# A change to a kernel

A Trainium2 kernel in Tile. Each change is traced through the code before it is run; then its result is given, and at the end why.

## The inputs

From the reference program:

~~~python
D_MODEL = 1024
BATCH = 1
SEQ = 2048
DEPTH = 1
DEC_BATCH = 8
DEC_SEQ = 1
PAST_LEN = 512
PAGE_SIZE = 128
D_MIX = D_MODEL
D_ATT = D_MIX // 2
D_CHK = D_MIX - D_ATT
HEAD_DIM = 64
N_HEADS = D_ATT // HEAD_DIM
CHUNK = 128
CH_GROUP = 128
N_GROUPS = D_CHK // CH_GROUP
Q_BLOCK = 128
EPS = 1e-6
SCALE = HEAD_DIM ** -0.5
SPLIT_IDX = (D_ATT, 2 * D_ATT, 3 * D_ATT, 3 * D_ATT + N_HEADS, 4 * D_ATT + N_HEADS,
             4 * D_ATT + N_HEADS + D_CHK, 4 * D_ATT + N_HEADS + 2 * D_CHK)
D_IN = 4 * D_ATT + N_HEADS + 3 * D_CHK
kernel_name = 'hymba_fox_chunk_gmlp_decode_step'
_drawn_inputs = setup_inputs
def setup_inputs(seed: int = 0) -> dict:
    key = jax.random.key(seed)
    ks = jax.random.split(key, 16)
    f32 = jnp.float32
    n_pages = PAST_LEN // PAGE_SIZE
    n_used = DEC_BATCH * n_pages
    n_phys = n_used + (n_used + 3) // 4
    nrm = jax.random.normal
    x_prompt = nrm(ks[0], (BATCH, SEQ, D_MODEL), f32)
    x_sample = nrm(ks[1], (DEC_BATCH, DEC_SEQ, D_MODEL), f32)
    cache_k = nrm(ks[2], (DEPTH, n_phys, PAGE_SIZE, N_HEADS, HEAD_DIM), f32)
    cache_v = nrm(ks[3], (DEPTH, n_phys, PAGE_SIZE, N_HEADS, HEAD_DIM), f32)
    cache_logf = jax.nn.log_sigmoid(3.0 + nrm(ks[4], (DEPTH, n_phys, PAGE_SIZE, N_HEADS), f32))
    page_table = jax.random.permutation(ks[5], n_phys)[:n_used].reshape(DEC_BATCH, n_pages).astype(jnp.int32)
    g_norm = 1.0 + 0.02 * nrm(ks[6], (DEPTH, D_MODEL), f32)
    w_in = nrm(ks[7], (DEPTH, D_MODEL, D_IN), f32) * D_MODEL ** -0.5
    b_f = 3.0 + 0.5 * nrm(ks[8], (DEPTH, N_HEADS), f32)
    g_q = 1.0 + 0.02 * nrm(ks[9], (DEPTH, HEAD_DIM), f32)
    g_k = 1.0 + 0.02 * nrm(ks[10], (DEPTH, HEAD_DIM), f32)
    g_v = 1.0 + 0.02 * nrm(ks[11], (DEPTH, D_CHK), f32)
    w_s = nrm(ks[12], (DEPTH, N_GROUPS, CHUNK, CHUNK), f32) * CHUNK ** -0.5
    b_s = 1.0 + 0.1 * nrm(ks[13], (DEPTH, N_GROUPS, CHUNK), f32)
    w_out = nrm(ks[14], (DEPTH, D_MIX, D_MODEL), f32) * D_MIX ** -0.5
    return {'x_prompt': x_prompt, 'x_sample': x_sample, 'cache_k': cache_k, 'cache_v': cache_v,
            'cache_logf': cache_logf, 'page_table': page_table, 'g_norm': g_norm, 'w_in': w_in,
            'b_f': b_f, 'g_q': g_q, 'g_k': g_k, 'g_v': g_v, 'w_s': w_s, 'b_s': b_s, 'w_out': w_out}
def setup_inputs(seed=0):
    import zlib
    import numpy as np
    out = dict(_drawn_inputs(seed))
    spreads = {}
    factors = {'cache_logf': 3.08, 'g_norm': 2.721, 'g_q': 25.047, 'g_v': 7.463}
    for name, (base, spread) in spreads.items():
        noise = np.random.default_rng([zlib.crc32(name.encode()), seed]).standard_normal(out[name].shape)
        drawn = base * np.exp(spread * noise) if base else spread * noise
        out[name] = __import__('jax').numpy.asarray(drawn.astype(out[name].dtype))
    for name, factor in factors.items():
        out[name] = (out[name] * factor).astype(out[name].dtype)
    return out
~~~

## The kernel

This version passes the check below. Parts that the changes do not touch are left out, as marked.

~~~python
from contextlib import ExitStack
import concourse.bass as bass
import concourse.tile as tile
from concourse import bass_utils, mybir
from concourse.masks import make_identity
from concourse._compat import with_exitstack
F32 = mybir.dt.float32
F32R = mybir.dt.float32r
BF16 = mybir.dt.bfloat16
I32 = mybir.dt.int32
AF = mybir.ActivationFunctionType
ALU = mybir.AluOpType
AX = mybir.AxisListType
PSUM = bass.MemoryType.PSUM
DRAM = bass.MemoryType.DRAM
P = 128
SEQ = 2048
D = 1024
KT = D // P
NT = SEQ // P
NH = 8
HD = 64
NG = 4
EPS = 1e-6
SCALE = HD ** -0.5
BIG = 1e30
DB = 8
NPG = 4
D_IN = 3592
OQ, OK, OV, OF = 0, 512, 1024, 1536
OZA, OU, OGV, OZC = 1544, 2056, 2568, 3080
NCP = 2
FILL = 0.42
LAG = 4600.0
AVLAG = 3
WK = 10
FGAP = 3000.0
NSC = 3
NTP = 2
NAV = 2
KB0 = (0, 4, 12, 24)
QCS = (0, 1, 2, 3)
POOLSUM = (1, 3)
MLEAD = 1.5
MOFF = 0.2
ACLAG = 4000.0
DEC = 10
@with_exitstack
def hymba_step(ctx, tc, x_prompt, x_sample, cache_k, cache_v, cache_logf, page_table, g_norm, w_in,
               b_f, g_q, g_k, g_v, w_s, b_s, w_out,
               y_prompt, y_sample, k_prompt, v_prompt, logf_prompt,
               k_sample, v_sample, logf_sample, gv_sample):
    nc = tc.nc
# ... lines 54 to 70 left out
    const = ctx.enter_context(tc.tile_pool(name="const", bufs=1))
    big = ctx.enter_context(tc.tile_pool(name="big", bufs=16))
    med = ctx.enter_context(tc.tile_pool(name="med", bufs=11))
    wk = ctx.enter_context(tc.tile_pool(name="wk", bufs=WK))
    sm = ctx.enter_context(tc.tile_pool(name="sm", bufs=12))
    dr = ctx.enter_context(tc.tile_pool(name="dr", bufs=1, space=DRAM))
    cnt = [0]
    def tname(t):
        cnt[0] += 1
        return f"{t}_{cnt[0]}"
    def s8(dt=F32, t="s8"):
        return big.tile([P, 2048], dt, tag="s8", name=tname(t))
    def s4(dt=F32, t="s4"):
        return med.tile([P, D], dt, tag="s4", name=tname(t))
    def raw2():
        return med.tile([P, 512], F32, tag="raw", bufs=3, name=tname("raw"))
    def s2(dt=F32, t="s2"):
        return wk.tile([P, 512], dt, tag="t2", name=tname(t))
    def small(n):
        return sm.tile([P, 8], F32, tag="sm", name=tname("sm"))[:, :n]
    pool_of = {}
    def bank(tag, n=512):
        pool, bufs = pool_of[tag]
        return pool.tile([P, n], F32, tag=tag, bufs=bufs, name=tname(tag))
    class Pe:
        clock = 0.0
        waiting = []
        given = 0
    def pe(ns):
        Pe.clock += ns
    def later(ns, fn):
        Pe.given += 1
        Pe.waiting.append((Pe.clock + ns, Pe.given, fn))
        Pe.waiting.sort(key=lambda w_: w_[:2])
    def pump(all_=False):
        while Pe.waiting and (all_ or Pe.waiting[0][0] <= Pe.clock):
            Pe.waiting.pop(0)[2]()
    def mm(out, lhsT, rhs, start, stop, ns):
        nc.tensor.matmul(out, lhsT, rhs, start=start, stop=stop)
        pe(ns)
    def transpose(out, in_, idn):
        nc.tensor.transpose(out, in_, idn)
        pe(109)
    ctx.enter_context(tc.manual_schedule(engines={mybir.EngineType.PE}))
    ident = const.tile([P, P], F32, name="ident")
    make_identity(nc, ident)
    identb = const.tile([P, P], BF16, name="identb")
# ... lines 118 to 122 left out
    maskb = const.tile([P, 2, P], BF16, name="maskb")
# ... lines 124 to 129 left out
    mhalf = const.tile([P, 8], F32, name="mhalf")
    nc.gpsimd.memset(mhalf, -0.5)
    zero1 = const.tile([P, 1], F32, name="zero1")
    nc.gpsimd.memset(zero1, 0.0)
    pt_sb = const.tile([1, DB * NPG], I32, name="pt_sb")
    nc.gpsimd.dma_start(pt_sb, page_table.rearrange("b n -> (b n)").unsqueeze(0))
    gT = const.tile([P, KT], F32, name="gT")
    nc.scalar.dma_start(gT, g_norm[0].rearrange("(k p) -> p k", p=P), allow_slow_non_contiguous=True)
    gqk = const.tile([P, 2, HD], F32, name="gqk")
# ... lines 139 to 141 left out
    bfb = const.tile([P, NH], F32, name="bfb")
    nc.gpsimd.dma_start(bfb, b_f[0].partition_broadcast(P))
    gvT = const.tile([P, NG], F32, name="gvT")
    nc.gpsimd.dma_start(gvT, g_v[0].rearrange("(g c) -> c g", g=NG), allow_slow_non_contiguous=True)
    bsb = const.tile([P, NG, P], F32, name="bsb")
    nc.gpsimd.dma_start(bsb.rearrange("p g t -> p (g t)"),
                        b_s[0].rearrange("g t -> (g t)").partition_broadcast(P))
    w00 = const.tile([DB, NG], F32, name="w00")
    nc.gpsimd.dma_start(w00, w_s[0][:, 0, 0].partition_broadcast(DB), allow_slow_non_contiguous=True)
    fz_all = const.tile([P, NT, NH], F32, name="fz_all")
    last = const.tile([NH, 4], F32, name="last")
    kbias = const.tile([P, NH, 40], F32, name="kbias")
    qref = const.tile([P, NH, 4], F32, name="qref")
    wst = s4(F32R, "wst").rearrange("s (g t) -> s g t", g=NG)
    hTs = const.tile([P, KT, 40], F32R, name="hTs")
    qk_hi = dr.tile([2 * 512, SEQ], F32, name="qk_hi")
    qk_lo = dr.tile([2 * 512, SEQ], F32, name="qk_lo")
    v_st = dr.tile([SEQ, NH, P], F32, name="v_st")
    mixT = dr.tile([512, SEQ], F32, name="mixT")
    mT = dr.tile([512, SEQ], F32, name="mT")
    zT = dr.tile([512, SEQ], F32, name="zT")
    aT = dr.tile([2, 512, SEQ], F32, name="aT")
    cT = dr.tile([NH, SEQ], F32, name="cT")
    rT = dr.tile([NH, SEQ], F32, name="rT")
    p_s = dr.tile([DB, D_IN], F32, name="p_s")
    q_s = dr.tile([DB, 512], F32, name="q_s")
    ones_d = dr.tile([2, SEQ], F32, name="ones_d")
    mrow = dr.tile([NH, 2, SEQ], F32, name="mrow")
    lastd = dr.tile([NH, 4], F32, name="lastd")
    tiny = dr.tile([3, DB, NH], F32, name="tiny")
    def rstd_of(ss, n, rows, inv_n):
        r = small(n)[:rows]
        nc.gpsimd.tensor_scalar(r, ss, inv_n, EPS, op0=ALU.mult, op1=ALU.add)
        nc.gpsimd.tensor_tensor(r, r, mhalf[:rows, :n], op=ALU.pow)
        return r
    def split(hi, lo, src, eng):
        if eng == "act":
            nc.scalar.copy(hi, src)
        else:
            nc.gpsimd.tensor_scalar(hi, src, 1.0, 0.0, op0=ALU.mult, op1=ALU.add)
        nc.vector.tensor_tensor(lo, src, hi.bitcast(F32), op=ALU.subtract)
    def split_weights(hi, lo, src, g, eng):
        if eng == "act":
            nc.scalar.activation(hi, src, AF.Copy, scale=g)
        else:
            nc.gpsimd.tensor_scalar(hi, src, g, 0.0, op0=ALU.mult, op1=ALU.add)
        nc.vector.scalar_tensor_tensor(lo, src, g, hi.bitcast(F32), op0=ALU.mult, op1=ALU.subtract)
    def log_sigmoid(out, z, rows, n):
# ... lines 190 to 202 left out
        nc.vector.scalar_tensor_tensor(out, z, 0.0, c, op0=ALU.min, op1=ALU.subtract)
    def load_unit(segs, raws=None):
        n = sum(m for _, m in segs)
        out = []
        for k in range(KT):
            if k % 2 == 0:
                hi, lo = (s4(F32R, t)[:, :2 * n].rearrange("p (k f) -> p k f", k=2) for t in ("wh", "wl"))
            raw = (raws[k] if raws else raw2())[:, :n]
            c0 = 0
            for (o, m) in segs:
                nc.sync.dma_start(raw[:, c0:c0 + m], w[k * P:(k + 1) * P, o:o + m])
                c0 += m
            split_weights(hi[:, k % 2], lo[:, k % 2], raw, gT[:, k:k + 1], "pool" if k % 2 else "act")
            out.append((hi[:, k % 2], lo[:, k % 2]))
        return out
    hT = []
    def norm_tile(xa, xv, rows=P):
        nc.sync.dma_start(xv, xa)
        junk = wk.tile([P, D], BF16, tag="t2", name=tname("junk"))[:rows]
        ss = small(1)[:rows]
        nc.scalar.activation(junk, xv, AF.Square, bias=zero1[:rows], accum_out=ss)
        r = rstd_of(ss, 1, rows, 1.0 / D)
        nc.vector.tensor_scalar(xv, xv, r, None, op0=ALU.mult)
        return xv
    xpair = {}
    def norm_prompt(i):
        if i < NT - 2:
            if i % 2 == 0:
                xpair[i // 2] = s8(t="xp")
            xv = xpair[i // 2][:, (i % 2) * D:(i % 2 + 1) * D]
        else:
            xv = s4(t="xt")
        return norm_tile(x[i * P:(i + 1) * P], xv)
# ... lines 236 to 239 left out
        hi, lo = hT[c]
# ... lines 241 to 248 left out
    def turn_sample(hv):
        pt = bank("tp")
        for k in range(KT):
            transpose(pt[:, k * DB:(k + 1) * DB], hv[:, k * P:(k + 1) * P], ident[:DB, :DB])
        p3 = pt[:, :KT * DB].rearrange("p (k t) -> p k t", k=KT)
        nc.vector.memset(hTs.bitcast(F32), 0.0)
        split(hTs[:, :, 0:DB], hTs[:, :, 32:32 + DB], p3, "act")
    def tok_products(unit, n, i):
        hi, lo = hT[i // 2]
        t = slice((i % 2) * P, (i % 2 + 1) * P)
        po = bank("acc")
        for k in range(KT):
            wh, wl = unit[k]
            mm(po[:, :n], hi[:, k, t], wh, k == 0, False, n * 0.422)
            mm(po[:, :n], hi[:, k, t], wl, False, False, n * 0.422)
            mm(po[:, :n], lo[:, k, t], wh, False, k == KT - 1, n * 0.422)
            pump()
        return po
    def sample_products(unit, n, segs):
        po = bank("acc")
        for k in range(KT):
            wh, wl = unit[k]
            mm(po[:40, :n], hTs[:, k], wh, k == 0, False, n * 0.422)
            mm(po[:40, :n], hTs[:, k], wl, False, k == KT - 1, n * 0.422)
            pump()
        t = s2()
        nc.scalar.copy(t[:DB, :n], po[32:32 + DB, :n])
        nc.vector.tensor_tensor(t[:DB, :n], t[:DB, :n], po[:DB, :n], op=ALU.add)
        c0 = 0
        for (o, m) in segs:
            nc.gpsimd.dma_start(p_s[:, o:o + m], t[:DB, c0:c0 + m])
            c0 += m
    def normed(src, n, width, rows=P):
        sq = s2(t="sq")[:rows, :n * width]
        nc.scalar.activation(sq, src, AF.Square, bias=zero1[:rows])
        ss = small(n)[:rows]
        nc.vector.tensor_reduce(ss, sq.rearrange("p (n d) -> p n d", n=n), axis=AX.X, op=ALU.add)
        r = rstd_of(ss, n, rows, 1.0 / width)
        o = s2(t="nrm")[:rows]
        ov = o[:, :n * width].rearrange("p (n d) -> p n d", n=n)
        nc.vector.tensor_tensor(ov, src.rearrange("p (n d) -> p n d", n=n),
                                r.unsqueeze(2).to_broadcast([rows, n, width]), op=ALU.mult)
        return o, ov
    def mul_g(ov, a, b, gap, width, rows=P):
        nc.vector.tensor_tensor(ov[:, a:b], ov[:, a:b], gap.unsqueeze(1).to_broadcast([rows, b - a, width]),
                                op=ALU.mult)
    def qkv_tile(u, unit, i):
        po = tok_products(unit, 392 if u == 3 else 384, i)
        t0 = i * P
        hs = list(range(6 * u, 6 * u + 6))
        nq = len([h for h in hs if h < 8])
        nk = len([h for h in hs if 8 <= h < 16])
        nv = len([h for h in hs if h >= 16])
        m = nq + nk
        if m:
            o, ov = normed(po[:, :m * HD], m, HD)
            if nq:
                mul_g(ov, 0, nq, gqk[:, 0], HD)
            if nk:
                mul_g(ov, nq, m, gqk[:, 1], HD)
                h0 = hs[nq] - 8
                nc.sync.dma_start(k_out[t0:t0 + P, h0 * HD:(h0 + nk) * HD], o[:, nq * HD:m * HD])
            cols = m * HD
            f0 = hs[0] * HD
            def turn():
                pt = bank("tp")
                for j in range(m // 2):
                    transpose(pt[:, j * P:(j + 1) * P], o[:, j * P:(j + 1) * P], ident)
                hi, lo = s2(F32R, "qkh")[:, :cols], s2(F32R, "qkl")[:, :cols]
                split(hi, lo, pt[:, :cols], "act")
                for src, dst in ((hi, qk_hi), (lo, qk_lo)):
                    nc.sync.dma_start(dst[f0:f0 + cols, t0:t0 + P].rearrange("(j p) t -> p j t", p=P),
                                      src.rearrange("p (j t) -> p j t", t=P).bitcast(F32))
            later(LAG, turn)
        if nv:
            c0 = m * HD
            h0 = hs[m] - 16
            vo = s2(t="vo")
            nc.scalar.copy(vo[:, :nv * HD], po[:, c0:c0 + nv * HD])
            nc.sync.dma_start(v_out[t0:t0 + P, h0 * HD:(h0 + nv) * HD], vo[:, :nv * HD])
            for a in range(0, nv, 4):
                b = min(nv, a + 4)
                sv = s2(F32R, "vs")[:, :(b - a) * P].rearrange("p (n e) -> p n e", e=P)
                pv = po[:, c0 + a * HD:c0 + b * HD].rearrange("p (n d) -> p n d", d=HD)
                split(sv[:, :, :HD], sv[:, :, HD:], pv, "act")
                nc.sync.dma_start(v_st[t0:t0 + P, h0 + a:h0 + b], sv.bitcast(F32))
        if u == 3:
            nc.vector.tensor_tensor(fz_all[:, i], po[:, 384:392], bfb, op=ALU.add)
# ... lines 337 to 339 left out
        hi, lo = s2(F32R, "gvh"), s2(F32R, "gvl")
# ... lines 341 to 358 left out
    def feat_steps(po, unit, f0, cp):
        for cc in range(2):
            hi, lo = hT[2 * cp + cc]
            pv = po[:, cc * 256:(cc + 1) * 256]
            for k in range(KT):
                wh, wl = unit[k]
                a, b = wh[:, f0:f0 + P], wl[:, f0:f0 + P]
                mm(pv, a, hi[:, k], k == 0, False, 109)
                mm(pv, a, lo[:, k], False, False, 109)
                mm(pv, b, hi[:, k], False, k == KT - 1, 109)
                yield 327
    def run_steps(g):
        for n, _ in enumerate(g):
            pump()
            if n % DEC == DEC - 1:
                next(dgen, None)
    def twice_silu(po):
        th, sz = s2(t="th"), s2(t="sz")
        nc.scalar.activation(th, po, AF.Tanh, bias=zero1, scale=0.5)
        nc.vector.scalar_tensor_tensor(sz, th, 1.0, po, op0=ALU.add, op1=ALU.mult)
        return sz
    def cols_of(t, f, cp):
        return t[f * P:(f + 1) * P, cp * 512:(cp + 1) * 512]
    def u_steps(unit, f0, f, cp, tag):
        mx = s2(t="mxu")
        nc.sync.dma_start(mx, cols_of(mixT, f, cp))
        po = bank(tag)
        yield from feat_steps(po, unit, f0, cp)
        nc.vector.scalar_tensor_tensor(mx, mx, 0.5, po, op0=ALU.mult, op1=ALU.mult)
        return mx
    def zc_steps(unit, f0, f, cp, tag, mx):
        po = bank(tag)
        yield from feat_steps(po, unit, f0, cp)
        sz = twice_silu(po)
        nc.gpsimd.tensor_tensor(mx, mx, sz, op=ALU.mult)
        nc.sync.dma_start(cols_of(mT, f, cp), mx)
    def za_steps(unit, f0, f, cp, tag):
        po = bank(tag)
        yield from feat_steps(po, unit, f0, cp)
        nc.sync.dma_start(cols_of(zT, f, cp), twice_silu(po))
    def uz_steps(uu, fu, uc, fc, f, cp, tag):
        mx = yield from u_steps(uu, fu, f, cp, tag)
        yield from zc_steps(uc, fc, f, cp, tag, mx)
    def gates():
        css = []
        on = s2(t="on")[:8]
        nc.vector.memset(on, 1.0)
        nc.sync.dma_start(ones_d.rearrange("r (n t) -> (r n) t", n=4), on)
        ones8 = s2(t="ones8")[:NH]
        nc.vector.memset(ones8, 1.0)
        lf = s2(t="lf")[:, :NT * NH]
        log_sigmoid(lf, fz_all.rearrange("p n h -> p (n h)"), P, NT * NH)
        lf3 = lf.rearrange("p (n h) -> p n h", h=NH)
        nc.sync.dma_start(lf_out.rearrange("(n p) h -> p n h", p=P), lf3, allow_slow_non_contiguous=True)
        def turn():
            for b in range(4):
                pt = bank("tp")
                for j in range(4):
                    transpose(pt[:NH, j * P:(j + 1) * P], lf3[:, 4 * b + j], ident)
                lT, cs = s2(t="lT")[:NH], s2(t="cs")[:NH]
                nc.scalar.copy(lT, pt[:NH])
                nc.vector.tensor_tensor_scan(cs, ones8, lT, 0.0 if b == 0 else last[:, b - 1:b],
                                             op0=ALU.mult, op1=ALU.add)
                nc.vector.tensor_copy(last[:, b:b + 1], cs[:, 511:512])
                nc.sync.dma_start(cT[:, b * 512:(b + 1) * 512], cs)
                css.append(cs)
            later(8000, turn_back)
        def turn_back():
            nc.sync.dma_start(lastd, last)
            nc.vector.memset(qref, 0.0)
            nc.sync.dma_start(qref[:, :, 1:4], lastd[:, 0:3].partition_broadcast(P),
                              allow_slow_non_contiguous=True)
            pt = bank("tp")
            for n in range(NT):
                transpose(pt[:, n * NH:(n + 1) * NH], css[n // 4][:, (n % 4) * P:(n % 4 + 1) * P], ident[:NH, :NH])
            cK = pt[:, :NT * NH].rearrange("p (n h) -> p h n", h=NH)
            for c in range(4):
                o, n = KB0[c], 4 * c + 4
                nc.vector.tensor_tensor(kbias[:, :, o:o + n], qref[:, :, c:c + 1].to_broadcast([P, NH, n]),
                                        cK[:, :, :n], op=ALU.subtract)
        later(8000, turn)
    B = DB
    BH = DB * NH
    am_s = dr.tile([B, D], F32, name="am_s")
    z_s = dr.tile([B, 512], F32, name="z_s")
    o_s = dr.tile([B, 512], F32, name="o_s")
    def silu2(z):
        th = s2(t="th")[:B]
        nc.scalar.activation(th, z, AF.Tanh, bias=zero1[:B], scale=0.5)
        nc.vector.scalar_tensor_tensor(th, th, 1.0, z, op0=ALU.add, op1=ALU.mult)
        return th
    def from_ps(o, n=512):
        t = s2(t="ps")[:B, :n]
        nc.sync.dma_start(t, p_s[:, o:o + n])
        return t
    def decode_gate():
        gvn, _ = normed(from_ps(OGV), NG, P, rows=B)
        gvb = s2(t="gvb")[:B]
        nc.sync.dma_start(gvb, g_v[0].partition_broadcast(B))
        nc.vector.tensor_tensor(gvn, gvn, gvb, op=ALU.mult)
        nc.sync.dma_start(gvs_out, gvn)
        m2 = s2(t="m2")[:B]
        m3 = m2.rearrange("p (g c) -> p g c", g=NG)
        nc.vector.tensor_tensor(m3, gvn.rearrange("p (g c) -> p g c", g=NG),
                                w00.unsqueeze(2).to_broadcast([B, NG, P]), op=ALU.mult)
        nc.vector.tensor_tensor(m3, m3, bsb[:B, :, 0:1].to_broadcast([B, NG, P]), op=ALU.add)
        nc.vector.scalar_tensor_tensor(m2, m2, 0.5, from_ps(OU), op0=ALU.mult, op1=ALU.mult)
        nc.vector.tensor_tensor(m2, m2, silu2(from_ps(OZC)), op=ALU.mult)
        nc.sync.dma_start(am_s[:, 512:], m2)
        nc.sync.dma_start(z_s, silu2(from_ps(OZA)))
    def decode_qk():
        nc.sync.dma_start(vs_out, p_s[:, OV:OV + 512])
        qk = []
        for (gi, o) in ((0, OQ), (1, OK)):
            t, ov = normed(from_ps(o), NH, HD, rows=B)
            mul_g(ov, 0, NH, gqk[:B, gi], HD, rows=B)
            qk.append(t)
        qn, kn = qk
        nc.sync.dma_start(ks_out, kn)
        nc.sync.dma_start(q_s, qn)
        t = s2(t="qk")[:B]
        nc.vector.tensor_tensor(t, qn, kn, op=ALU.mult)
        sself = small(NH)[:B]
        nc.vector.tensor_reduce(sself, t.rearrange("p (n d) -> p n d", n=NH), axis=AX.X, op=ALU.add)
        nc.sync.dma_start(tiny[1], sself)
        fz2 = from_ps(OF, NH)
        nc.vector.tensor_tensor(fz2, fz2, bfb[:B], op=ALU.add)
        lf2 = s2(t="lf2")[:B, :NH]
        log_sigmoid(lf2, fz2, B, NH)
        nc.sync.dma_start(lfs_out, lf2)
        nc.sync.dma_start(tiny[0], lf2)
    dmas = [None, None]
    def page_loads(b, g, jobs):
        prev = dmas.pop(0)
        at = pt_sb[0:1, b * NPG + g:b * NPG + g + 1]
        with (tc.issue_after(prev.ins) if prev is not None else ExitStack()):
            reg = nc.sync.value_load(at, min_val=0, max_val=n_phys - 1)
        for src, dst in jobs:
            ins = nc.sync.dma_start(dst, src[bass.ds(reg, 1)].rearrange("o p f -> (o p) f"))
        dmas.append(ins)
    def decode_attention():
# ... lines 500 to 516 left out
        pt = bank("tp")
# ... lines 518 to 521 left out
        pt = bank("tp")
# ... lines 523 to 542 left out
        pt = bank("tp")
# ... lines 544 to 546 left out
        onef, oner = keep[:, 768:776], const.tile([P, 8], F32R, name="oner")
# ... lines 548 to 566 left out
            def summed(b=b, hi=hi, lo=lo):
                po = bank("tp")
                mm(po[:8], oner, hi, True, False, 216)
                mm(po[:8], oner, lo, False, True, 216)
                t = s2(t="ob")[:1]
                nc.scalar.copy(t, po[:1])
                nc.sync.dma_start(o_s[b:b + 1], t)
# ... lines 574 to 589 left out
    def out_sample(am):
        pt = bank("tp")
        for k in range(KT):
            transpose(pt[:, k * B:(k + 1) * B], am[:, k * P:(k + 1) * P], ident[:B, :B])
        p3 = pt[:, :KT * B].rearrange("p (k t) -> p k t", k=KT)
        amT = s2(F32R, "amTs")[:, :KT * 40].rearrange("p (k t) -> p k t", k=KT)
        nc.vector.memset(amT.bitcast(F32), 0.0)
        split(amT[:, :, 0:B], amT[:, :, 32:32 + B], p3, "act")
        xys = s4(t="xys")[:B]
        nc.sync.dma_start(xys, xs)
        yield
        for f in range(2):
            po = bank("acc")
            for k in range(KT):
                wh, wl = (t[:, f * 512:(f + 1) * 512] for t in wo_hl[k])
                mm(po[:40], amT[:, k], wh, k == 0, False, 216)
                mm(po[:40], amT[:, k], wl, False, k == KT - 1, 216)
            t = s2(t="so")[:B]
            nc.scalar.copy(t, po[32:32 + B])
            nc.vector.tensor_tensor(t, t, po[:B], op=ALU.add)
            xf = xys[:, f * 512:(f + 1) * 512]
            nc.vector.tensor_tensor(xf, t, xf, op=ALU.add)
        nc.sync.dma_start(ys, xys)
    SEGS = [[(0, 384)], [(384, 384)], [(768, 384)], [(1152, 392)],
            [(OGV, 512)], [(OU, 256), (OZC, 256)], [(OU + 256, 256), (OZC + 256, 256)], [(OZA, 512)]]
    WID = [sum(m for _, m in s) for s in SEGS]
    order = [3, 0, 1, 2, 4, 5, 6, 7]
    dgen = decode_attention()
    with ExitStack() as p1:
        psa = p1.enter_context(tc.tile_pool(name="psa", bufs=2, space=PSUM, reuse_waits="tile"))
        pool_of.update(acc=(psa, 4), tp=(psa, 2), pm=(psa, 2))
        normd = {0: norm_prompt(0)}
        raws = [s8(t="wraw") for _ in range(2)]
        units = {order[0]: load_unit(SEGS[order[0]], [raws[k // 4][:, (k % 4) * 512:(k % 4 + 1) * 512]
                                                      for k in range(KT)])}
# ... lines 625 to 627 left out
        nc.gpsimd.dma_start(wsr3, w_s[0].rearrange("g t s -> t g s"))
        nc.gpsimd.affine_select(wsr3, wsr3, pattern=[[0, NG], [-1, P]], compare_op=ALU.is_ge, fill=0.0,
                                base=0, channel_multiplier=1)
        def mix_weights():
            wsp = bank("tp")
            for g in range(NG):
                transpose(wsp[:, g * P:(g + 1) * P], wsr[:, g * P:(g + 1) * P], ident)
            wsp3 = wsp.rearrange("s (g t) -> s g t", g=NG)
            split(wst[:, :, :P], wst[:, :, P:], wsp3, "act")
        for pos, u in enumerate(order):
            unit = units.pop(u)
            nxt = order[pos + 1] if pos + 1 < len(order) else None
            if u <= 4:
                for i in range(NT):
                    if pos == 0:
                        if i == 0:
                            turn_tile(0, normd.pop(0))
                        if i + 2 < NT:
                            normd[i + 2] = norm_prompt(i + 2)
                        elif i + 2 == NT:
                            normd["s"] = norm_tile(xs, s4(t="xt")[:DB], DB)
                        if i + 1 < NT:
                            turn_tile(i + 1, normd.pop(i + 1))
                        else:
                            turn_sample(normd.pop("s"))
                        if i == 3:
                            mix_weights()
                    if u <= 3:
                        qkv_tile(u, unit, i)
                    else:
                        gv_tile(unit, i)
                    if i == (NT - 1 if pos == 0 else 7) and nxt is not None:
                        units[nxt] = load_unit(SEGS[nxt])
                sample_products(unit, WID[u], SEGS[u])
                if u == 3:
                    gates()
                if u == 2:
                    decode_qk()
            else:
                sample_products(unit, WID[u], SEGS[u])
                for cp in range(NCP):
                    if u < 7:
                        for f in range(2):
                            run_steps(uz_steps(unit, f * P, unit, 256 + f * P, 2 * (u - 5) + f, cp, "acc"))
                    else:
                        for f in range(4):
                            run_steps(za_steps(unit, f * P, f, cp, "acc"))
                    if u == 7 and cp == 0:
                        decode_gate()
                    if cp == 1 and nxt is not None:
                        units[nxt] = load_unit(SEGS[nxt])
        pump(all_=True)
    p2 = ctx.enter_context(ExitStack())
    psb = p2.enter_context(tc.tile_pool(name="psb", bufs=1, space=PSUM, reuse_waits="tile"))
    pool_of.update(sc=(psb, NSC), tp=(psb, NTP), av=(psb, NAV), fl=(psb, 1))
    def fill_weights(o):
        hi, lo = (s4(F32R, t).rearrange("p (k f) -> p k f", k=KT) for t in ("fh", "fl"))
        for half in range(2):
            raw = raw2().rearrange("p (k f) -> p k f", k=4)
            nc.sync.dma_start(raw, w[half * 512:(half + 1) * 512, o:o + P].rearrange("(k p) f -> p k f", p=P))
            for k in range(4):
                kk = 4 * half + k
                nc.gpsimd.tensor_scalar(raw[:, k], raw[:, k], gT[:, kk:kk + 1], 0.0, op0=ALU.mult, op1=ALU.add)
            sl = slice(4 * half, 4 * half + 4)
            nc.gpsimd.tensor_scalar(hi[:, sl], raw, 1.0, 0.0, op0=ALU.mult, op1=ALU.add)
            nc.gpsimd.tensor_tensor(lo[:, sl], raw, hi[:, sl].bitcast(F32), op=ALU.subtract)
        return [(hi[:, k], lo[:, k]) for k in range(KT)]
    def filler():
        jobs = [(o + f * P, f) for f in range(4) for o in (OZA, OU, OZC)] if NCP < 4 else []
        nxt = fill_weights(jobs[0][0]) if jobs else None
        mxs = {}
        for n, (o, f) in enumerate(jobs):
            unit = nxt
            if n + 1 < len(jobs):
                nxt = fill_weights(jobs[n + 1][0])
            for cp in range(NCP, 4):
                if n % 3 == 0:
                    yield from za_steps(unit, 0, f, cp, "fl")
                elif n % 3 == 1:
                    mxs[cp] = yield from u_steps(unit, 0, f, cp, "fl")
                else:
                    yield from zc_steps(unit, 0, f, cp, "fl", mxs.pop(cp))
                yield 0
    fgen = filler()
    debt, hold = [0.0], [0.0]
    def fill(ns):
        debt[0] += ns
        while debt[0] > 0 and Pe.clock >= hold[0]:
            got = next(fgen, None)
            if got is None:
                return
            if got == 0:
                hold[0] = Pe.clock + FGAP
            debt[0] -= got
    def load_head(h):
        k1, nb, k2, vst = s8(F32R, "k1"), s8(t="nb"), s8(F32R, "k2"), s8(F32R, "vst")
        b = 512 + h * HD
        nc.sync.dma_start(k1[:HD].bitcast(F32), qk_hi[b:b + HD])
        nc.sync.dma_start(k1[HD:].bitcast(F32), qk_lo[b:b + HD])
        q1 = load_hi(h, 0)
        nc.sync.dma_start(nb, cT[h].partition_broadcast(P))
        nc.sync.dma_start(k2[:HD].bitcast(F32), qk_hi[b:b + HD])
        nc.sync.dma_start(k2[HD:HD + 2].bitcast(F32), ones_d)
        v3 = vst.rearrange("p (n e) -> p n e", e=P)
        nc.sync.dma_start(v3.bitcast(F32), v_st[:, h].rearrange("(n p) e -> p n e", p=P))
        return dict(h=h, k1=k1, k2=k2, nb=nb, vst=v3, q1=q1)
    def pieces(nk):
        n = (nk + 511) // 512
        if nk % n == 0 and (nk // n) % 2 == 0 and nk // n >= 256:
            return [(a * (nk // n), nk // n) for a in range(n)]
        return [(a * 512, min(512, nk - a * 512)) for a in range(n)]
    def load_queries(h, c):
        t = s4(F32R, "q2")
        a, cs = h * HD, slice(c * 512, (c + 1) * 512)
        nc.sync.dma_start(t[:HD, :512].bitcast(F32), qk_hi[a:a + HD, cs])
        nc.sync.dma_start(t[HD:, :512].bitcast(F32), qk_hi[a:a + HD, cs])
        nc.sync.dma_start(t[:HD, 512:].bitcast(F32), qk_lo[a:a + HD, cs])
        nc.sync.dma_start(t[HD:HD + 2, 512:].bitcast(F32), mrow[h, :, cs])
        return t
    def load_hi(h, c):
        t = s4(F32R, "q1")
        a, cs = h * HD, slice(c * 1024, (c + 1) * 1024)
        nc.sync.dma_start(t[:HD].bitcast(F32), qk_hi[a:a + HD, cs])
        nc.sync.dma_start(t[HD:].bitcast(F32), qk_hi[a:a + HD, cs])
        return t
    def maxima(hd):
        h = hd["h"]
        mn = sm.tile([P, NT], F32, tag="mn", bufs=2, name=tname("mn"))
        for c in range(2):
            q = hd["q1"]
            if c == 0:
                hd["q1"] = load_hi(h, 1)
            for i in range(8 * c, 8 * c + 8):
                part = small(4)
                cut = pieces((i + 1) * P)
                for n, (c0, m) in enumerate(cut):
                    sp = bank("tp")[:, :m]
                    end = n == len(cut) - 1
                    mm(sp, q[:, (i % 8) * P:(i % 8 + 1) * P], hd["k1"][:, c0:c0 + m], True, not end, max(m, 256) * 0.422)
                    if end:
                        mm(sp[:, m - P:], identb, maskb[:, 0], False, True, 56)
                    nc.vector.tensor_tensor_reduce(out=sp, in0=sp, in1=hd["nb"][:, c0:c0 + m], scale=1.0,
                                                   scalar=(3.0e38 if n == 0 else part[:, n - 1:n]),
                                                   op0=ALU.add, op1=ALU.min,
                                                   accum_out=mn[:, i:i + 1] if end else part[:, n:n + 1])
                    yield m * 0.422
        md = sm.tile([P, NT], F32, tag="md", bufs=2, name=tname("md"))
        mx = sm.tile([P, 2, NT], F32R, tag="mx", bufs=2, name=tname("mx"))
        nc.gpsimd.tensor_tensor(md.rearrange("p (c n) -> p c n", c=4), qref[:, h].unsqueeze(2).to_broadcast([P, 4, 4]),
                                mn.rearrange("p (c n) -> p c n", c=4), op=ALU.subtract)
        nc.gpsimd.tensor_scalar(mx[:, 0], md, 1.0, 0.0, op0=ALU.mult, op1=ALU.add)
        nc.gpsimd.tensor_tensor(mx[:, 1], md, mx[:, 0].bitcast(F32), op=ALU.subtract)
        def turn():
            pt = bank("tp")
            transpose(pt[:2 * NT, :P], mx.rearrange("p r n -> p (r n)").bitcast(F32), ident)
            t = s2(t="mt")[:2 * NT, :P]
            nc.scalar.copy(t, pt[:2 * NT, :P])
            nc.sync.dma_start(mrow[h].rearrange("r (n p) -> (r n) p", p=P), t)
        later(2500, turn)
    avq = []
    def run_av(keep):
        while len(avq) > keep:
            avq.pop(0)()
    due = {}
    def flush(slot, fn=None):
        if slot in due and fn in (None, due[slot]):
            due.pop(slot)()
    def values(hd):
        h = hd["h"]
        pump(all_=True)
        rs = sm.tile([P, NT], F32, tag="rs", bufs=2, name=tname("rs"))
        nxt = load_queries(h, QCS[0])
        for at, c in enumerate(QCS):
            q = nxt
            if at < 3:
                nxt = load_queries(h, QCS[at + 1])
            acc = aux[:, (at % 2) * 512:(at % 2 + 1) * 512]
            st = {}
            for kt in range(4 * c + 4):
                n0 = max(0, kt - 4 * c) * P
                ns = max(512 - n0, 256) * 0.422
                sp = bank("sc")
                ks = slice(kt * P, (kt + 1) * P)
                mm(sp[:, n0:], hd["k1"][:, ks], q[:, n0:512], True, False, ns)
                if kt >= 4 * c:
                    mm(sp[:, n0:n0 + P], identb, maskb[:, 1], False, False, 56)
                mm(sp[:, n0:], hd["k2"][:HD + 2, ks], q[:HD + 2, 512 + n0:], False, True, ns)
                if kt == 0:
                    flush(at % 2)
                p = acc if kt == 0 else s2(t="p")
                nc.scalar.activation(p[:, n0:], sp[:, n0:], AF.Exp, bias=kbias[:, h, KB0[c] + kt:KB0[c] + kt + 1], scale=-1.0)
                hi, lo = s2(F32R, "ph"), s2(F32R, "pl")
                split(hi[:, n0:], lo[:, n0:], p[:, n0:], "act")
                if kt > 0:
                    (nc.gpsimd if c in POOLSUM else nc.vector).tensor_tensor(acc[:, n0:], acc[:, n0:], p[:, n0:], op=ALU.add)
                def step(kt=kt, hi=hi, lo=lo, n0=n0, ns=ns, acc=acc, c=c, st=st, at=at):
                    if kt == 0:
                        st["av"] = bank("av")
                    av, fin = st["av"], kt == 4 * c + 3
                    mm(av[:, n0:], hd["vst"][:, kt], hi[:, n0:], kt == 0, False, ns)
                    mm(av[:, n0:], hd["vst"][:, kt], lo[:, n0:], False, fin, ns)
                    if fin:
                        t = s2(t="at")
                        nc.scalar.copy(t, av)
                        for e in range(2):
                            o = h * HD
                            nc.sync.dma_start(aT[e, o:o + HD, c * 512:(c + 1) * 512], t[e * HD:(e + 1) * HD])
                        def add_up():
                            pt = bank("tp")
                            for j in range(4):
                                transpose(pt[:, j * P:(j + 1) * P], acc[:, j * P:(j + 1) * P], ident)
                            nc.vector.tensor_reduce(rs[:, 4 * c:4 * c + 4], pt.rearrange("p (j k) -> p j k", j=4),
                                                    axis=AX.X, op=ALU.add)
                        due[at % 2] = add_up
                        later(ACLAG, lambda: flush(at % 2, add_up))
                avq.append(step)
                c0 = Pe.clock
                run_av(AVLAG)
                yield 2 * ns + Pe.clock - c0
        def done():
            nc.vector.reciprocal(rs, rs)
            pt = bank("tp")
            transpose(pt[:NT, :P], rs, ident)
            t = s2(t="rt")[:NT, :P]
            nc.scalar.copy(t, pt[:NT, :P])
            nc.sync.dma_start(rT[h].rearrange("(n p) -> n p", p=P), t)
        avq.append(lambda: later(ACLAG + 3000, done))
    MT = 17408 * 0.422
    VT = 17408 * 0.422 * 4
    def merge(vg, mg, ratio):
        vdone = mdone = 0.0
        while vg or mg:
            if mg and (not vg or mdone / MT <= (vdone / VT - MOFF) * MLEAD):
                c = next(mg, None)
                if c is None:
                    mg = None
                    continue
                mdone += c
            else:
                c = next(vg, None)
                if c is None:
                    vg = None
                    continue
                vdone += c
            fill(c * ratio)
            pump()
    heads = {0: load_head(0)}
    aux = s8(t="aux")
    for _ in dgen:
        pass
    merge(None, maxima(heads[0]), 2.0)
    for h in range(NH):
        hd = heads.pop(h)
        if h + 1 < NH:
            heads[h + 1] = load_head(h + 1)
        merge(values(hd), maxima(heads[h + 1]) if h + 1 < NH else None, FILL)
    run_av(0)
    pump(all_=True)
    hold[0] = 0.0
    while next(fgen, None) is not None:
        pass
    p2.close()
    psc = ctx.enter_context(tc.tile_pool(name="psc", bufs=1, space=PSUM, reuse_waits="tile"))
    pool_of.update(acc=(psc, 5), tp=(psc, 3))
    wo_hl = []
    for k in range(KT):
        if k < 7:
            t = s8(F32R, "wo")
            hi, lo = t[:, :D], t[:, D:]
        else:
            hi, lo = s4(F32R, "woh"), s4(F32R, "wol")
        for b in range(2):
            raw = raw2()
            nc.sync.dma_start(raw, wo[k * P:(k + 1) * P, b * 512:(b + 1) * 512])
            split(hi[:, b * 512:(b + 1) * 512], lo[:, b * 512:(b + 1) * 512], raw, "pool" if b else "act")
        wo_hl.append((hi, lo))
    def rows_of(t, t0):
        return t[:, t0:t0 + P].rearrange("(k p) t -> p k t", p=P)
    def out_tile(i):
        t0 = i * P
        az = s4(t="az")
        a4, z4 = (az[:, b * 512:(b + 1) * 512].rearrange("p (k t) -> p k t", k=4) for b in range(2))
        m4, r4, b4 = (s2(t=t).rearrange("p (k t) -> p k t", k=4) for t in ("m4", "r4", "b4"))
        nc.sync.dma_start(a4, rows_of(aT[0], t0))
        nc.sync.dma_start(b4, rows_of(aT[1], t0))
        nc.sync.dma_start(z4, rows_of(zT, t0))
        nc.sync.dma_start(m4, rows_of(mT, t0))
        rv = rT[:, t0:t0 + P].rearrange("(k o) t -> o k t", o=2)
        for o in range(2):
            nc.sync.dma_start(r4[o * HD:(o + 1) * HD], rv[o].partition_broadcast(HD))
        xy = s4(t="xy")
        nc.sync.dma_start(xy, x[t0:t0 + P])
        nc.gpsimd.tensor_tensor(a4, a4, b4, op=ALU.add)
        nc.gpsimd.tensor_tensor(z4, z4, r4, op=ALU.mult)
        nc.vector.scalar_tensor_tensor(a4, a4, 0.5, z4, op0=ALU.mult, op1=ALU.mult)
        hi, lo = (s4(F32R, t).rearrange("p (k t) -> p k t", k=KT) for t in ("amh", "aml"))
        split(hi[:, 4:], lo[:, 4:], m4, "act")
        split(hi[:, :4], lo[:, :4], a4, "act")
        for f in range(2):
            fs = slice(f * 512, (f + 1) * 512)
            po = bank("acc")
            for n, k in enumerate((4, 5, 6, 7, 0, 1, 2, 3)):
                wh, wl = wo_hl[k]
                mm(po, hi[:, k], wh[:, fs], n == 0, False, 216)
                mm(po, hi[:, k], wl[:, fs], False, False, 216)
                mm(po, lo[:, k], wh[:, fs], False, n == KT - 1, 216)
                yield 648
            nc.vector.tensor_tensor(xy[:, fs], xy[:, fs], po, op=ALU.add)
        nc.sync.dma_start(y[t0:t0 + P], xy)
    outs = [out_tile(i) for i in range(NT)]
    am = decode_out()
    for i, g in enumerate(outs):
        for _ in g:
            pump()
        if i == 12:
            gs = out_sample(am)
            next(gs)
        if i == 13:
            next(gs, None)
_INS = ['x_prompt', 'x_sample', 'cache_k', 'cache_v', 'cache_logf', 'page_table', 'g_norm', 'w_in',
        'b_f', 'g_q', 'g_k', 'g_v', 'w_s', 'b_s', 'w_out']
_OUTS = [((1, 2048, 1024), 'float32'), ((8, 1, 1024), 'float32'), ((1, 1, 2048, 8, 64), 'float32'),
         ((1, 1, 2048, 8, 64), 'float32'), ((1, 1, 2048, 8), 'float32'), ((1, 8, 1, 8, 64), 'float32'),
         ((1, 8, 1, 8, 64), 'float32'), ((1, 8, 1, 8), 'float32'), ((1, 8, 1, 4, 128), 'float32')]
def kernel(**inputs):
# ... lines 953 to 959 left out
    for name in _INS:
        a = _np.ascontiguousarray(inputs[name])
        arrays[f"in_{name}_dram"] = a
        args.append(nc.dram_tensor(f"in_{name}_dram", a.shape, _mybir.dt.from_np(a.dtype), kind="ExternalInput").ap())
    for i, (shape, dtype) in enumerate(_OUTS):
        dt = _mybir.dt.from_np(_np.dtype(dtype))
        args.append(nc.dram_tensor(f"out_{i}_dram", shape, dt, kind="ExternalOutput").ap())
# ... lines 967 to 971 left out
~~~

## The check

Each version is built for the chip and then run in the instruction-level simulator with its race detector on. The run must end, and the outputs must be finite and agree with the reference within bounds. A version can fail by a data race, a semaphore race, a deadlock, NaN or inf, wrong values, a read of memory that it has not written, or a refusal by the build. The simulator fills memory that was never written with NaN and refuses most reads of bytes that still belong to an earlier tile. Tile gives a tile its slot at its first write; tiles of one tag take their slots in the order in which the code first writes them, while other ready work may be reordered; a deadlock over slots is found when the kernel is built. The race detector takes semaphore waits and drains, with what follows from them, as order. Queue order serves between TensorE's matmuls and transposes, except in the row-tile case below; on another engine it does not order a compute instruction's write after an earlier compute instruction's read, whatever the distance. It also counts as data races, when nothing orders them, two engines on one PSUM bank and 32-partition quadrant, reads included; two matmuls from different row tiles of one tiling mode into one bank and quadrant; and two Pool instructions in which different Q7 cores both read or both write the same 16 partitions, the cores being counted from each operand's start partition. A wait on an engine's compute instruction covers its earlier compute instructions. Most reads of SBUF or PSUM bytes last written under another tensor's name are refused, padding included.

## Change 1, to the kernel above

~~~diff
--- before.py
+++ after.py
@@ -33,6 +33,7 @@
 FILL = 0.42
 LAG = 4600.0
 AVLAG = 3
+NPAIR = 5
 WK = 10
 FGAP = 3000.0
 NSC = 3
@@ -40,11 +41,12 @@
 NAV = 2
 KB0 = (0, 4, 12, 24)
 QCS = (0, 1, 2, 3)
-POOLSUM = (1, 3)
-MLEAD = 1.5
-MOFF = 0.2
+POOLSUM = (0, 1, 2, 3)
+AHEAD = 0.6
+QLEAD = 4
+PRE = 2.0
 ACLAG = 4000.0
-DEC = 10
+DEC = 6
 @with_exitstack
 def hymba_step(ctx, tc, x_prompt, x_sample, cache_k, cache_v, cache_logf, page_table, g_norm, w_in,
                b_f, g_q, g_k, g_v, w_s, b_s, w_out,
@@ -652,6 +654,8 @@
                             turn_sample(normd.pop("s"))
                         if i == 3:
                             mix_weights()
+                    if u == 4 and i == 4:
+                        decode_qk()
                     if u <= 3:
                         qkv_tile(u, unit, i)
                     else:
@@ -661,8 +665,6 @@
                 sample_products(unit, WID[u], SEGS[u])
                 if u == 3:
                     gates()
-                if u == 2:
-                    decode_qk()
             else:
                 sample_products(unit, WID[u], SEGS[u])
                 for cp in range(NCP):
@@ -737,6 +739,9 @@
             return [(a * (nk // n), nk // n) for a in range(n)]
         return [(a * 512, min(512, nk - a * 512)) for a in range(n)]
     def load_queries(h, c):
+        while (h, c) not in shifted:
+            if next(mgen, None) is None:
+                pump(all_=True)
         t = s4(F32R, "q2")
         a, cs = h * HD, slice(c * 512, (c + 1) * 512)
         nc.sync.dma_start(t[:HD, :512].bitcast(F32), qk_hi[a:a + HD, cs])
@@ -771,39 +776,47 @@
                                                    op0=ALU.add, op1=ALU.min,
                                                    accum_out=mn[:, i:i + 1] if end else part[:, n:n + 1])
                     yield m * 0.422
-        md = sm.tile([P, NT], F32, tag="md", bufs=2, name=tname("md"))
-        mx = sm.tile([P, 2, NT], F32R, tag="mx", bufs=2, name=tname("mx"))
-        nc.gpsimd.tensor_tensor(md.rearrange("p (c n) -> p c n", c=4), qref[:, h].unsqueeze(2).to_broadcast([P, 4, 4]),
-                                mn.rearrange("p (c n) -> p c n", c=4), op=ALU.subtract)
-        nc.gpsimd.tensor_scalar(mx[:, 0], md, 1.0, 0.0, op0=ALU.mult, op1=ALU.add)
-        nc.gpsimd.tensor_tensor(mx[:, 1], md, mx[:, 0].bitcast(F32), op=ALU.subtract)
+                if i % 4 == 3:
+                    shifts(h, i // 4, mn)
+    shifted = set()
+    def shifts(h, c, mn):
+        mx = sm.tile([P, 2, 4], F32R, tag="mx", bufs=2, name=tname("mx"))
+        m4 = mn[:, 4 * c:4 * c + 4]
+        md = small(4)
+        nc.vector.tensor_scalar(md, m4, -1.0, qref[:, h, c:c + 1], op0=ALU.mult, op1=ALU.add)
+        nc.vector.tensor_copy(mx[:, 0], md)
+        nc.vector.tensor_tensor(mx[:, 1], md, mx[:, 0].bitcast(F32), op=ALU.subtract)
         def turn():
+            shifted.add((h, c))
             pt = bank("tp")
-            transpose(pt[:2 * NT, :P], mx.rearrange("p r n -> p (r n)").bitcast(F32), ident)
-            t = s2(t="mt")[:2 * NT, :P]
-            nc.scalar.copy(t, pt[:2 * NT, :P])
-            nc.sync.dma_start(mrow[h].rearrange("r (n p) -> (r n) p", p=P), t)
-        later(2500, turn)
+            transpose(pt[:8, :P], mx.rearrange("p r n -> p (r n)").bitcast(F32), ident)
+            t = s2(t="mt")[:8, :P]
+            nc.scalar.copy(t, pt[:8, :P])
+            for r in range(2):
+                nc.sync.dma_start(mrow[h, r, c * 512:(c + 1) * 512].rearrange("(n p) -> n p", p=P), t[4 * r:4 * r + 4])
+        later(1500, turn)
     avq = []
     def run_av(keep):
         while len(avq) > keep:
             avq.pop(0)()
     due = {}
+    nt = [0]
+    qload = {}
     def flush(slot, fn=None):
         if slot in due and fn in (None, due[slot]):
             due.pop(slot)()
     def values(hd):
         h = hd["h"]
-        pump(all_=True)
         rs = sm.tile([P, NT], F32, tag="rs", bufs=2, name=tname("rs"))
-        nxt = load_queries(h, QCS[0])
         for at, c in enumerate(QCS):
-            q = nxt
-            if at < 3:
-                nxt = load_queries(h, QCS[at + 1])
-            acc = aux[:, (at % 2) * 512:(at % 2 + 1) * 512]
+            q = qload.pop((h, c))
+            acc = accs[at % 2]
             st = {}
             for kt in range(4 * c + 4):
+                if kt == 4 * c + 4 - QLEAD:
+                    to = (h, QCS[at + 1]) if at < 3 else (h + 1, QCS[0])
+                    if to[0] < NH:
+                        qload[to] = load_queries(*to)
                 n0 = max(0, kt - 4 * c) * P
                 ns = max(512 - n0, 256) * 0.422
                 sp = bank("sc")
@@ -816,7 +829,9 @@
                     flush(at % 2)
                 p = acc if kt == 0 else s2(t="p")
                 nc.scalar.activation(p[:, n0:], sp[:, n0:], AF.Exp, bias=kbias[:, h, KB0[c] + kt:KB0[c] + kt + 1], scale=-1.0)
-                hi, lo = s2(F32R, "ph"), s2(F32R, "pl")
+                pair = ring[nt[0] % NPAIR]
+                nt[0] += 1
+                hi, lo = pair[:, :512], pair[:, 512:]
                 split(hi[:, n0:], lo[:, n0:], p[:, n0:], "act")
                 if kt > 0:
                     (nc.gpsimd if c in POOLSUM else nc.vector).tensor_tensor(acc[:, n0:], acc[:, n0:], p[:, n0:], op=ALU.add)
@@ -854,33 +869,38 @@
         avq.append(lambda: later(ACLAG + 3000, done))
     MT = 17408 * 0.422
     VT = 17408 * 0.422 * 4
-    def merge(vg, mg, ratio):
-        vdone = mdone = 0.0
-        while vg or mg:
-            if mg and (not vg or mdone / MT <= (vdone / VT - MOFF) * MLEAD):
-                c = next(mg, None)
-                if c is None:
-                    mg = None
-                    continue
-                mdone += c
-            else:
-                c = next(vg, None)
-                if c is None:
-                    vg = None
-                    continue
-                vdone += c
-            fill(c * ratio)
-            pump()
-    heads = {0: load_head(0)}
-    aux = s8(t="aux")
-    for _ in dgen:
-        pass
-    merge(None, maxima(heads[0]), 2.0)
+    heads = {}
+    def all_maxima():
+        for h in range(NH):
+            yield from maxima(heads[h])
+    mgen = all_maxima()
+    heads[0] = load_head(0)
+    aux = s8(F32R, "aux")
+    ring = [aux[:, :D], aux[:, D:]] + [s4(F32R, "pair") for _ in range(NPAIR - 2)]
+    accs = [s2(t="acc") for _ in range(2)]
+    mdone = 0.0
+    while mdone < AHEAD * MT:
+        c = next(mgen)
+        mdone += c
+        fill(c * PRE)
+        pump()
+    qload[0, QCS[0]] = load_queries(0, QCS[0])
     for h in range(NH):
-        hd = heads.pop(h)
         if h + 1 < NH:
             heads[h + 1] = load_head(h + 1)
-        merge(values(hd), maxima(heads[h + 1]) if h + 1 < NH else None, FILL)
+        vdone = 0.0
+        for c in values(heads[h]):
+            vdone += c
+            fill(c * FILL)
+            pump()
+            while mdone / MT < min(h + vdone / VT + AHEAD, NH):
+                m = next(mgen, None)
+                if m is None:
+                    mdone = NH * MT
+                    break
+                mdone += m
+                fill(m * FILL)
+                pump()
     run_av(0)
     pump(all_=True)
     hold[0] = 0.0
~~~

### Trace

1. The hunks in order.
 - Constants: `NPAIR = 5`, `AHEAD`, `QLEAD`, `PRE` are new. `POOLSUM` covers every chunk, `DEC` goes from 10 to 6, `MLEAD` and `MOFF` go.
 - `decode_qk()` moves from after unit 2 to unit 4, `i == 4`.
 - `load_queries` gains a loop on `shifted`, driving `mgen`.
 - `maxima` hands each four rows to `shifts`. `mx` becomes [P,2,4], `md` comes from tag `sm`, and `mrow` is written per chunk.
 - `values` takes queries from `qload`, accumulators from `accs` (tag t2), and hi/lo from `ring` (two halves of `aux`, three s4 tiles).
 - `merge` is replaced by a loop over `values` and one generator of all maxima. `for _ in dgen: pass` is gone.

2. `decode_qk` reads `p_s` at OQ, OK, OV and OF. These come from `sample_products` of units 0 to 3. `order` is 3,0,1,2,4,..., so all four are traced before unit 4. It writes `q_s` and `tiny`; `dgen` is first advanced by `run_steps` in unit 5, later still. Its peak of t2 tiles is about four (`qn`, a `ps`, `sq`, `nrm`), and none needs TensorE. `gv_tile` is partly left out, so its pending tiles are not counted. The printed order holds.

3. Does `dgen` still finish? `run_steps` restarts `n` each call. A `uz_steps` call yields 32 times: n = 5, 11, 17, 23, 29 give five advances, over eight calls 40. A `za_steps` call yields 16: n = 5 and 11, over eight calls 16. In all 56, against 24 + 8 = 32 before, when the drain took the rest. Whether 56 suffices depends on the yields of `decode_attention`, whose lines are left out. If it falls short, `o_s` would lack rows. Nothing printed decides this; it stays the main uncertainty. Callbacks such as `summed` are flushed by `pump(all_=True)` ending p1, before `psb` opens.

4. Shapes in `shifts`. `md` = -1.0 * mn + `qref[:, h, c:c + 1]`, which equals the old qref minus mn. One immediate and one [P,1] fp32 pointer scalar are legal on VectorE. `mx` as [P, 8] transposes into `pt[:8, :P]`, row 4r + n. Rows `t[4 * r:4 * r + 4]` go to `mrow[h, r, c*512:...]` as (n p), giving token c*512 + n*128 + p, which is tile i = 4c + n. This matches the old layout. A rounding difference of `tensor_copy` into F32R would move only a per-query shift; the row sum `rs` is taken from the same `p`, so it cancels.

5. Can the `shifted` loop run away? It calls `next(mgen)` without pumping until exhaustion, so a shift emitted but not yet turned would drive `mgen` into an unloaded `heads[h]`. Each load must therefore find its turn done. Shift c of a head comes at 10, 36, 78, 136 of 136 units: 0.074, 0.265, 0.574, 1.0 of MT.
 - (0,0): loaded at 0.6. The gap of about 0.53 * 7346 = 3900 ns exceeds 1500, with a pump every piece.
 - (h,1): loaded at kt = 0 of c = 0, maxima at h + 0.6. Gap 0.335 * 7346 = 2460 ns, above 1500.
 - (h,2): loaded at c = 1, kt = 4. `vdone` = 3456 of 17408, 0.2, so maxima is at 0.8, many values steps past 0.574.
 - (h,3): loaded at c = 2, kt = 8. `vdone` = 8960/17408 = 0.515; the shift came at 0.4. The values between cost 0.115 * 29386 = 3380 ns, above 1500.
 - (h+1,0): loaded at c = 3, kt = 12, 0.948 + 0.6 = h + 1.55 against h + 1.074.
 So the loop normally does nothing.

6. The last shift. `shifts(h, 3)` runs only on the `next` after the last yield. For h < 7 that call enters head h + 1, loaded at the start of head h. For h = 7 the condition may stop at `mdone/MT` equal to 8 before that call. Then `load_queries(7, 3)` calls `next(mgen, None)`, which runs the shift and returns None, and `pump(all_=True)` runs `turn`, which adds (7,3). If rounding leaves `mdone` low, the main loop makes the call and breaks on None. Either way it ends.

7. Which heads does `mgen` reach? At the end of head h, `vdone/VT` is 17920/17408 = 1.03, so the limit is h + 1.63: head h + 1, present. No KeyError.

8. The ring. Step k writes pair k % 5. `run_av(AVLAG)` with 3 runs step k's matmuls right after step k + 3 is appended; step k + 5 rewrites the pair. Reader is traced before writer, so Tile sees a write after read and adds the wait. The `done` lambda in `avq` only shortens the pending list. Diagonal tiles write and read only `n0:`. The halves are F32R, as the matmuls want.

9. `accs`: slot at % 2 is written at kt = 0 after `flush(at % 2)`. `due` for the earlier user was set by its final step, run at kt = 2 of the next chunk: chunk 3 of head h registers at head h + 1, at = 0, kt = 2, and slot 1 is flushed at at = 1. At kt = 0, n0 is 0, so all 512 columns are written. GpSimd adds two SBUF operands, all from partition 0; legal.

10. s4 slots, 11 in tag. In traced order: three pairs for all of phase 2, four for `fh`/`fl` of the current and next filler unit, two `q2` (old, next), two `q1`. For `q1`: when `load_head(h + 1)` runs, maxima of h is at 0.6, past 0.265, so only `load_hi(h, 1)` lives besides the new one; when `load_hi(h + 1, 1)` runs, head h's is finished. The sum is 3 + 4 + 2 + 2 = 11. It fits exactly, and each new tile waits only on tiles whose readers are already traced, so PE's fixed order does not close a cycle.

11. Other tags. s8: two heads give 8, the previous `vst` 1, `aux` 1: 10 of 16. t2: `accs` 2, `mxs` 2, the rest brief, where hi/lo formerly held 8. `mx` has two slots: c3 to the next c0 takes 540 maxima units, hence about 2160 of values plus 818 ns, above 1500, so a third never meets two unturned. `mn` and `rs` alternate by head, and `done` is due at least 3000 ns after the last `add_up`.

12. The removed `pump(all_=True)` in `values` guarded `mrow`; `shifted.add` inside `turn` replaces it, since the `mrow` DMAs are traced in that same call before `load_queries` proceeds. `gates` callbacks for `kbias` and `qref` are emptied at the end of p1.

13. Weighing. No printed line yields a fault. The riskiest new access is the read of `mrow[h, :, cs]` in `load_queries`, closed by `while (h, c) not in shifted`. The tightest count is s4 at 11 of 11. What remains open is whether 56 advances exhaust the partly hidden `dgen`; a shortfall would show as a read of unwritten `o_s`. The forecast is a pass.

Verdict before the run: it passes the check (chance of passing: 73 in 100).

### Result

The version deadlocked.

~~~text
DeadlockException: Deadlock detected!
Tile raw_1358_8368 (needed by I-8369, InstDMACopy from kernel.py::689) is waiting for a slot of tag 'raw' of pool 'med' (bufs=3); all of that tag's slots are held by raw_1236_7796, raw_1237_7804, raw_1357_8360.
Tile aux_1126_7363 (needed by I-7622, InstTensorCopy from kernel.py::181) is waiting for a slot of tag 's8' of pool 'big' (bufs=16); all of that tag's slots are held by hh_103_649, hh_124_770, hh_145_891, hh_167_1013, hl_104_650, hl_125_771, hl_146_892, hl_168_1014, k1_1121_7350, k1_1195_7598, k2_1123_7352, k2_1197_7600, nb_1122_7351, nb_1196_7599, vst_1124_7353, vst_1198_7601.
If the tiles on a line above must be live at the same time, raise bufs= for their tag or give some of them another tag.
  line 987, in kernel: with _tile.TileContext(nc, schedule_with_timeline_sim=True) as tc:
~~~

## Trying a fix

Tag `s8` is full: eight `hh`/`hl` tiles, kept for the filler's `cp` 2 and 3, and `k1`, `nb`, `k2`, `vst` of two heads. `aux_1126` would be the 17th. It is created before `load_head(1)` but first written in `values`, after head 1's loads. Formerly `maxima(heads[0])` finished first, which freed `nb_1122`. Now the change stops at `AHEAD` 0.6, and the rest of those maxima follow the blocked `values` step in TensorE's order, so `nb_1122` is never freed. The `raw` line belongs to `fill_weights`, likely stalled behind it. A repair can give `aux` its slot before `load_head(1)`; then only `vst_1198`, needed a head later, waits for `nb_1122`. A write at the allocation does this without a 17th 8 KiB slot or a lower lead.

~~~diff
--- before.py
+++ after.py
@@ -877,4 +877,5 @@
     heads[0] = load_head(0)
     aux = s8(F32R, "aux")
+    nc.vector.memset(aux.bitcast(F32), 0.0)
     ring = [aux[:, :D], aux[:, D:]] + [s4(F32R, "pair") for _ in range(NPAIR - 2)]
     accs = [s2(t="acc") for _ in range(2)]
~~~

With `aux` placed after head 0, the filler, `aux` and one head hold 13 slots. Of each next head only `vst` must await the current `nb`, which its maxima free at 0.4 of the head. That head's values need neither, so no cycle remains. The memset uses the bitcast form already used for `hTs`. Tag `s4` at 11 of 11 and the 56 advances of the partly hidden `dgen` remain risks the deadlock may have hidden. Chance of passing: 77 in 100.

The patched version passed the check.

The run confirms that giving `aux` its slot before `load_head(1)` closes the deadlock, and neither feared risk showed: tag `s4` at 11 of 11 and the 56 advances of `dgen`. The patched version was not run on a chip. The patch cures the fault. It costs a write of `aux` whose values nothing uses, and it lets `vst` load only once `nb` goes. Splitting `load_head`, with `k2` and `vst` loaded after the previous maxima, would by the same count also fit, so the early slot for `aux` is one repair and not the only one. A lower `AHEAD`, named above beside a 17th slot, would not have helped: the maxima would end later and `nb` would live longer.

## Why change 1 failed

The deciding rule is that a tile takes its slot at its first write, not at the call that creates it, and that tiles of one tag are first written in code order. A count of a tag has to be made at those writes.

Before the change, `merge(None, maxima(heads[0]), 2.0)` traced all of head 0's maxima before head 1 was loaded. Head 0's `nb` was then dead, and 8 + 3 + 4 + 1 = 16 fitted exactly.

On a chip. The build stops while the instructions are being ordered, so no program exists and nothing reaches a chip.

The trace in hindsight. Step 11 went wrong: "two heads give 8, the previous `vst` 1, `aux` 1: 10 of 16". It left out the `hT` tiles, as if phase 1 had released them. `feat_steps` contains `hi, lo = hT[2 * cp + cc]`, and the filler calls it for `cp` 2 and 3. That read and the early stop at `AHEAD * MT` stood in the printed code; that the `hT` tiles are of tag `s8` is named by the message, since the lines that make them are left out.

Step 10 did make such a count for tag `s4`, and its 11 of 11 stands with the patched version. Step 1 noted that `merge` was replaced, but no step asked what its first call had done to end `nb`'s life. Step 13 carried the miscount on and called `s4` the tightest count. Step 9 is off by one at a head boundary, without harm: `done` also counts in `avq`, so the last step of chunk 3 runs at `kt` 1 of the next head, not 2. The doubt about `dgen` in step 3 is answered by the patched version: it has no drain of `dgen` in the printed code, and its outputs agree with the reference.

To carry over. When a change interleaves two phases that ran one after the other, recount each slot tag at the first write of every tile, including tiles that a filler still reads from an earlier phase, and find which tile's death used to make the room.
